# Holding the second half of the split hidden activations in DRAM between the two projection passes, with the input loads and the second pass reordered

A Trainium2 kernel in Tile, reviewed for correctness before it was run.

## The reference

~~~python
import functools
import jax, jax.numpy as jnp
from jax import lax
import numpy as np
D_MODEL = 1024
BATCH = 1
SEQ = 512
DEPTH = 1
DEC_BATCH = 8
DEC_SEQ = 4
PAST_LEN = 1024
PAGE_SIZE = 128
MIX_WIDTH = D_MODEL
HEAD_DIM = 64
RWKV_WIDTH = MIX_WIDTH // 2
RWKV_HEADS = RWKV_WIDTH // HEAD_DIM
ATTN_WIDTH = MIX_WIDTH - RWKV_WIDTH
ATTN_HEADS = ATTN_WIDTH // HEAD_DIM
KV_HEADS = 2
GROUP = ATTN_HEADS // KV_HEADS
DECAY_LORA = 64
AAA_LORA = 64
GATE_LORA = 128
N_RW_COLS = 3 * RWKV_WIDTH + DECAY_LORA + AAA_LORA + GATE_LORA
N_IN_COLS = N_RW_COLS + ATTN_WIDTH + 2 * KV_HEADS * HEAD_DIM
LNX_EPS = 64e-5
WINDOW = 128
ATT_BLOCK = 128
ATTN_SCALE = HEAD_DIM ** -0.5
ROPE_THETA = 500000.0
ROT_DIM = HEAD_DIM // 4
N_META = 16
N_KEYS = 128
N_EXPERTS = N_KEYS * N_KEYS
PEER_HEADS = 8
PEER_TOPK = 16
D_KEY = 256
D_HALF = D_KEY // 2
PEER_BLOCK = 256
NORM_EPS = 1e-5
NEG_INF = -1e30
F32 = jnp.float32
kernel_name = 'hymba_rwkv7_swa_sink_peer_step'
def rmsnorm(x, g):
    xf = x.astype(F32)
    y = xf * lax.rsqrt(jnp.mean(xf * xf, axis=-1, keepdims=True) + NORM_EPS)
    return (y * g.astype(F32)).astype(x.dtype)
def rope_partial(x, pos):
    half = ROT_DIM // 2
    inv_freq = ROPE_THETA ** (-jnp.arange(0, ROT_DIM, 2, dtype=F32) / ROT_DIM)
    ang = pos.astype(F32)[:, None] * inv_freq[None, :]
    cos = jnp.cos(ang)[None, :, None, :]
    sin = jnp.sin(ang)[None, :, None, :]
    xr = x[..., :ROT_DIM].astype(F32)
    x1, x2 = xr[..., :half], xr[..., half:]
    rot = jnp.concatenate([x1 * cos - x2 * sin, x2 * cos + x1 * sin], axis=-1).astype(x.dtype)
    return jnp.concatenate([rot, x[..., ROT_DIM:]], axis=-1)
def sink_probs(scores, mask, sinks):
    s = jnp.where(mask, scores, NEG_INF)
    sk = sinks.astype(F32)[:, :, None, None]
    m = jnp.maximum(jnp.max(s, axis=-1, keepdims=True), sk)
    p = jnp.exp(s - m)
    return p / (jnp.sum(p, axis=-1, keepdims=True) + jnp.exp(sk - m))
def attend_banded(q, k, v, sinks):
    B, L = q.shape[:2]
    front = (-L) % ATT_BLOCK
    n_blk = (L + front) // ATT_BLOCK
    padw = ((0, 0), (front, 0), (0, 0), (0, 0))
    qb = jnp.pad(q, padw).reshape(B, n_blk, ATT_BLOCK, KV_HEADS, GROUP, HEAD_DIM)
    kb = jnp.pad(k, padw).reshape(B, n_blk, ATT_BLOCK, KV_HEADS, HEAD_DIM)
    vb = jnp.pad(v, padw).reshape(B, n_blk, ATT_BLOCK, KV_HEADS, HEAD_DIM)
    prev = lambda t: jnp.pad(t, ((0, 0), (1, 0), (0, 0), (0, 0), (0, 0)))[:, :-1]
    keys = jnp.concatenate([prev(kb), kb], axis=2)
    vals = jnp.concatenate([prev(vb), vb], axis=2)
    qpos = (jnp.arange(L + front) - front).reshape(n_blk, ATT_BLOCK)
    kpos = jnp.concatenate([qpos - ATT_BLOCK, qpos], axis=1)
    dlt = qpos[:, :, None] - kpos[:, None, :]
    mask = (kpos[:, None, :] >= 0) & (dlt >= 0) & (dlt < WINDOW)
    scores = jnp.einsum('bnqkgd,bnskd->bnkgqs', qb, keys).astype(F32) * ATTN_SCALE
    p = sink_probs(scores, mask[None, :, None, None], sinks.reshape(KV_HEADS, GROUP))
    out = jnp.einsum('bnkgqs,bnskd->bnqkgd', p.astype(v.dtype), vals)
    out = out.reshape(B, L + front, ATTN_WIDTH)[:, front:]
    keep = min(WINDOW, L)
    return out, k[:, L - keep:], v[:, L - keep:]
def attend_window(q, k, v, sinks, k_buf, v_buf):
    B, S = q.shape[:2]
    wb = k_buf.shape[1]
    keys = jnp.concatenate([k_buf.astype(k.dtype), k], axis=1)
    vals = jnp.concatenate([v_buf.astype(v.dtype), v], axis=1)
    qpos = PAST_LEN + jnp.arange(S)
    kpos = jnp.concatenate([PAST_LEN - wb + jnp.arange(wb), qpos])
    dlt = qpos[:, None] - kpos[None, :]
    mask = (dlt >= 0) & (dlt < WINDOW)
    qg = q.reshape(B, S, KV_HEADS, GROUP, HEAD_DIM)
    scores = jnp.einsum('bqkgd,bskd->bkgqs', qg, keys).astype(F32) * ATTN_SCALE
    p = sink_probs(scores, mask, sinks.reshape(KV_HEADS, GROUP))
    out = jnp.einsum('bkgqs,bskd->bqkgd', p.astype(v.dtype), vals).reshape(B, S, ATTN_WIDTH)
    return out, keys[:, -wb:], vals[:, -wb:]
def wkv7_scan(r, decay, k, v, a_vec, b_vec, s0):
    def step(S, inp):
        r_t, w_t, k_t, v_t, a_t, b_t = inp
        sa = jnp.einsum('bhij,bhj->bhi', S, a_t)
        S = S * w_t[:, :, None, :] + sa[..., :, None] * b_t[:, :, None, :] + v_t[..., :, None] * k_t[:, :, None, :]
        y = jnp.einsum('bhij,bhj->bhi', S, r_t)
        return S, y
    xs = tuple(jnp.moveaxis(t, 1, 0) for t in (r, decay, k, v, a_vec, b_vec))
    S, ys = lax.scan(step, s0, xs)
    return jnp.moveaxis(ys, 0, 1), S
def rwkv7_time_mix(p, p_prev_row, s0, lp):
    B, T, _ = p.shape
    p_prev = jnp.concatenate([p_prev_row[:, None, :].astype(p.dtype), p[:, :-1]], axis=1)
    m = (p + (p_prev - p) * lp['mu_shift']).astype(F32)
    c = RWKV_WIDTH
    cuts = [c, 2 * c, 3 * c, 3 * c + DECAY_LORA, 3 * c + DECAY_LORA + AAA_LORA]
    xr, xk, xv, xw, xa, xg = jnp.split(m, cuts, axis=-1)
    w = -jax.nn.softplus(-(lp['w0'] + jnp.tanh(xw) @ lp['w_lora_w2'])) - 0.5
    decay = jnp.exp(-jnp.exp(w))
    a = jax.nn.sigmoid(lp['a0'] + xa @ lp['w_lora_a2'])
    g = jax.nn.sigmoid(xg) @ lp['w_lora_g2']
    heads = lambda t: t.reshape(B, T, RWKV_HEADS, HEAD_DIM)
    kk = heads(xk * lp['k_k'])
    kk = kk / jnp.maximum(jnp.sqrt(jnp.sum(kk * kk, axis=-1, keepdims=True)), 1e-12)
    kmod = xk * (1.0 + (a - 1.0) * lp['k_a'])
    r_h, k_h, v_h, a_h = heads(xr), heads(kmod), heads(xv), heads(a)
    y, S = wkv7_scan(r_h, heads(decay), k_h, v_h, -kk, kk * a_h, s0.astype(F32))
    mean = jnp.mean(y, axis=-1, keepdims=True)
    var = jnp.mean(jnp.square(y - mean), axis=-1, keepdims=True)
    y = ((y - mean) * lax.rsqrt(var + LNX_EPS)).reshape(B, T, RWKV_WIDTH) * lp['lnx_w'] + lp['lnx_b']
    y = y + (jnp.sum(r_h * k_h * lp['r_k'], axis=-1, keepdims=True) * v_h).reshape(B, T, RWKV_WIDTH)
    y = y * g
    return y.astype(p.dtype), S
def peer(h, lp):
    shp = h.shape
    t = h.reshape(-1, D_MODEL)
    n = t.shape[0]
    n_blk = -(-n // PEER_BLOCK)
    blocks = jnp.pad(t, ((0, n_blk * PEER_BLOCK - n), (0, 0))).reshape(n_blk, PEER_BLOCK, D_MODEL)
    w_query, sub_keys, eu, ev = lp['w_query'], lp['sub_keys'], lp['expert_u'], lp['expert_v']
    def block(hb):
        q = (hb @ w_query).reshape(PEER_BLOCK, PEER_HEADS, 2, D_HALF).astype(F32)
        s = jnp.einsum('thcd,cnd->thcn', q, sub_keys.astype(F32))
        s1, i1 = lax.top_k(s[:, :, 0], PEER_TOPK)
        s2, i2 = lax.top_k(s[:, :, 1], PEER_TOPK)
        cand = (s1[..., :, None] + s2[..., None, :]).reshape(PEER_BLOCK, PEER_HEADS, PEER_TOPK * PEER_TOPK)
        cidx = (i1[..., :, None] * N_KEYS + i2[..., None, :]).reshape(PEER_BLOCK, PEER_HEADS, PEER_TOPK * PEER_TOPK)
        top, sel = lax.top_k(cand, PEER_TOPK)
        idx = jnp.take_along_axis(cidx, sel, axis=-1).reshape(PEER_BLOCK, PEER_HEADS * PEER_TOPK)
        gate = jax.nn.softmax(top, axis=-1).reshape(PEER_BLOCK, PEER_HEADS * PEER_TOPK)
        pre = jnp.einsum('td,tkd->tk', hb, eu[idx]).astype(F32)
        act = jax.nn.gelu(pre, approximate=False) * gate
        return jnp.einsum('tk,tkd->td', act.astype(hb.dtype), ev[idx])
    out = lax.map(block, blocks).reshape(-1, D_MODEL)[:n]
    return out.reshape(shp)
def trunk_layer(x, pos, prev_h, s0, attend, lp):
    B, T = x.shape[:2]
    h = rmsnorm(x, lp['norm1_g'])
    proj = h @ lp['w_in']
    prev_proj = prev_h.astype(h.dtype) @ lp['w_in'][:, :N_RW_COLS]
    y_rw, s_new = rwkv7_time_mix(proj[..., :N_RW_COLS], prev_proj, s0, lp)
    o = N_RW_COLS
    q = proj[..., o:o + ATTN_WIDTH].reshape(B, T, ATTN_HEADS, HEAD_DIM)
    o += ATTN_WIDTH
    k = proj[..., o:o + KV_HEADS * HEAD_DIM].reshape(B, T, KV_HEADS, HEAD_DIM)
    o += KV_HEADS * HEAD_DIM
    v = proj[..., o:o + KV_HEADS * HEAD_DIM].reshape(B, T, KV_HEADS, HEAD_DIM)
    q = rope_partial(q, pos)
    k = rope_partial(k, pos)
    y_at, k_keep, v_keep = attend(q, k, v, lp['attn_sinks'])
    x = x + jnp.concatenate([y_rw, y_at], axis=-1) @ lp['w_out']
    x = x + peer(rmsnorm(x, lp['norm2_g']), lp)
    return x, (k_keep, v_keep, s_new, h[:, -1])
def setup_inputs(seed: int = 0) -> dict:
    key = jax.random.key(seed)
    ks = jax.random.split(key, 28)
    nrm = lambda k, shp, sc: jax.random.normal(k, shp, F32) * sc
    wb = min(WINDOW, PAST_LEN)
    return {
        'x_prompt': nrm(ks[0], (BATCH, SEQ, D_MODEL), 1.0),
        'x_sample': nrm(ks[1], (DEC_BATCH, DEC_SEQ, D_MODEL), 1.0),
        'cache_k_win': nrm(ks[2], (DEPTH, DEC_BATCH, wb, KV_HEADS, HEAD_DIM), 1.0),
        'cache_v_win': nrm(ks[3], (DEPTH, DEC_BATCH, wb, KV_HEADS, HEAD_DIM), 1.0),
        'state_wkv': nrm(ks[4], (DEPTH, DEC_BATCH, RWKV_HEADS, HEAD_DIM, HEAD_DIM), 0.1),
        'state_shift': nrm(ks[5], (DEPTH, DEC_BATCH, D_MODEL), 1.0),
        'meta_tokens': nrm(ks[6], (N_META, D_MODEL), 1.0),
        'norm1_g': 1.0 + nrm(ks[7], (DEPTH, D_MODEL), 0.02),
        'w_in': nrm(ks[8], (DEPTH, D_MODEL, N_IN_COLS), D_MODEL ** -0.5),
        'mu_shift': jax.random.uniform(ks[9], (DEPTH, N_RW_COLS), F32),
        'w0': jax.random.uniform(ks[10], (DEPTH, RWKV_WIDTH), F32, -6.0, -1.0),
        'w_lora_w2': nrm(ks[11], (DEPTH, DECAY_LORA, RWKV_WIDTH), 0.1),
        'a0': nrm(ks[12], (DEPTH, RWKV_WIDTH), 0.1),
        'w_lora_a2': nrm(ks[13], (DEPTH, AAA_LORA, RWKV_WIDTH), 0.1),
        'w_lora_g2': nrm(ks[14], (DEPTH, GATE_LORA, RWKV_WIDTH), GATE_LORA ** -0.5),
        'k_k': 0.85 + nrm(ks[15], (DEPTH, RWKV_WIDTH), 0.02),
        'k_a': 1.0 + nrm(ks[16], (DEPTH, RWKV_WIDTH), 0.02),
        'r_k': nrm(ks[17], (DEPTH, RWKV_HEADS, HEAD_DIM), 0.1),
        'lnx_w': 1.0 + nrm(ks[18], (DEPTH, RWKV_WIDTH), 0.02),
        'lnx_b': nrm(ks[19], (DEPTH, RWKV_WIDTH), 0.02),
        'attn_sinks': nrm(ks[20], (DEPTH, ATTN_HEADS), 0.5),
        'w_out': nrm(ks[21], (DEPTH, MIX_WIDTH, D_MODEL), MIX_WIDTH ** -0.5),
        'norm2_g': 1.0 + nrm(ks[22], (DEPTH, D_MODEL), 0.02),
        'w_query': nrm(ks[23], (DEPTH, D_MODEL, PEER_HEADS * D_KEY), D_MODEL ** -0.5),
        'sub_keys': nrm(ks[24], (DEPTH, 2, N_KEYS, D_HALF), D_HALF ** -0.5),
        'expert_u': nrm(ks[25], (DEPTH, N_EXPERTS, D_MODEL), D_MODEL ** -0.5),
        'expert_v': nrm(ks[26], (DEPTH, N_EXPERTS, D_MODEL), 0.2),
        'final_norm_g': 1.0 + nrm(ks[27], (D_MODEL,), 0.02),
    }
def reference(x_prompt, x_sample, cache_k_win, cache_v_win, state_wkv, state_shift, meta_tokens, norm1_g, w_in, mu_shift, w0, w_lora_w2, a0, w_lora_a2, w_lora_g2, k_k, k_a, r_k, lnx_w, lnx_b, attn_sinks, w_out, norm2_g, w_query, sub_keys, expert_u, expert_v, final_norm_g):
    B = x_prompt.shape[0]
    meta = jnp.broadcast_to(meta_tokens[None].astype(x_prompt.dtype), (B, N_META, D_MODEL))
    xp = jnp.concatenate([meta, x_prompt], axis=1)
    xs = x_sample
    pos_p = jnp.arange(N_META + x_prompt.shape[1])
    pos_s = PAST_LEN + jnp.arange(x_sample.shape[1])
    new_p = []
    new_s = []
    for l in range(DEPTH):
        lp = dict(norm1_g=norm1_g[l], w_in=w_in[l], mu_shift=mu_shift[l], w0=w0[l], w_lora_w2=w_lora_w2[l],
                  a0=a0[l], w_lora_a2=w_lora_a2[l], w_lora_g2=w_lora_g2[l], k_k=k_k[l], k_a=k_a[l], r_k=r_k[l],
                  lnx_w=lnx_w[l], lnx_b=lnx_b[l], attn_sinks=attn_sinks[l], w_out=w_out[l], norm2_g=norm2_g[l],
                  w_query=w_query[l], sub_keys=sub_keys[l], expert_u=expert_u[l], expert_v=expert_v[l])
        xp, st_p = trunk_layer(xp, pos_p, jnp.zeros((B, D_MODEL), xp.dtype),
                               jnp.zeros((B, RWKV_HEADS, HEAD_DIM, HEAD_DIM), F32), attend_banded, lp)
        xs, st_s = trunk_layer(xs, pos_s, state_shift[l], state_wkv[l],
                               functools.partial(attend_window, k_buf=cache_k_win[l], v_buf=cache_v_win[l]), lp)
        new_p.append(st_p)
        new_s.append(st_s)
    stk = lambda sts, i: jnp.stack([st[i] for st in sts], axis=0)
    y_prompt = rmsnorm(xp, final_norm_g)[:, N_META:]
    y_sample = rmsnorm(xs, final_norm_g)
    return (y_prompt, y_sample,
            stk(new_p, 0), stk(new_p, 1), stk(new_p, 2).astype(state_wkv.dtype), stk(new_p, 3),
            stk(new_s, 0), stk(new_s, 1), stk(new_s, 2).astype(state_wkv.dtype), stk(new_s, 3))
_drawn_inputs = setup_inputs
def setup_inputs(seed=0):
    import zlib
    import numpy as np
    out = dict(_drawn_inputs(seed))
    spreads = {}
    factors = {'k_k': 2.79,
     'lnx_w': 5.57,
     'lnx_b': 5.407,
     'attn_sinks': 8.0,
     'norm2_g': 10.747,
     'final_norm_g': 9.7}
    for name, (base, spread) in spreads.items():
        noise = np.random.default_rng([zlib.crc32(name.encode()), seed]).standard_normal(out[name].shape)
        drawn = base * np.exp(spread * noise) if base else spread * noise
        out[name] = __import__('jax').numpy.asarray(drawn.astype(out[name].dtype))
    for name, factor in factors.items():
        out[name] = (out[name] * factor).astype(out[name].dtype)
    return out
~~~

## The kernel before

This version passed the check below.

Parts that the change does not touch are left out, as marked.

~~~python
from contextlib import ExitStack
import itertools
import numpy as np
import concourse.bass as bass
import concourse.tile as tile
from concourse import mybir
from concourse._compat import with_exitstack
F32 = mybir.dt.float32
I32 = mybir.dt.int32
U32 = mybir.dt.uint32
AF = mybir.ActivationFunctionType
OP = mybir.AluOpType
AX = mybir.AxisListType
PSUM = bass.MemoryType.PSUM
D = 1024
NM = 16
W = 128
NB = 8
NS = 4
HD = 64
NEG = -1e30
DECAY = float(np.exp(-0.5))
SP = 57
NT = 4
GAT = 5
NC = 568
NA = 256
LAG = 2
WST = 3
UV = 5
AHEAD = 280
RATE_G = 0.8
RATE_D = 3.0
LATE = 2
GA = 6
_EARLY = set("m14 pa bt kt AR RW Bn Kn Vn g dx mpa mm".split())
EARLY = 14
XB = 4
HB = 4
CONSTS = 5
ORD = [12, 13, 4, 5, 6, 7, 0, 1, 2, 3, 8, 9, 10, 11, 14, 15, 16, 17, 18, 19]
BF16 = mybir.dt.bfloat16
F32R = mybir.dt.float32r
def _constants():
    s = np.arange(128)[:, None]
# ... lines 46 to 64 left out
    ms = np.tile(ms, (4, 1))
# ... lines 66 to 73 left out
    iota16 = np.tile(np.arange(16), (128, 1))
    first = np.tile([0, 16, 32, 40, 48, 52, 56, 60] + list(range(64, 72)), (128, 1))
# ... lines 76 to 80 left out
    parts = dict(lev=lev, ak=ak, spm=spm, sel=sel, m1=m1, rope=rope, iota16=iota16, first=first,
                 rks=rks, bones=bones, ms=ms, m0=m0, ident=np.eye(128), iota=np.tile(np.arange(128), (128, 1)))
    off, cols = {}, []
    n = 0
    for k, v in parts.items():
        v = np.asarray(v, np.float32)
        off[k] = (n, v.shape[1:])
        cols.append(v.reshape(128, -1))
        n += cols[-1].shape[1]
    return np.ascontiguousarray(np.concatenate(cols, 1)), off
_CONST, _OFF = _constants()
_MSO = _OFF["ms"][0]
def bc(ap, shape):
    return ap.to_broadcast(shape)
@with_exitstack
def hymba_step(ctx, tc, x_prompt, x_sample, cache_k, cache_v, state_wkv, state_shift, meta, norm1_g, w_in, mu, w0,
               w2, a0, a2, g2, k_k, k_a, r_k, lnx_w, lnx_b, sinks, w_out, norm2_g, w_query, sub_keys, eu, ev,
               fin_g, const, y_p, y_s, kw_p, vw_p, wkv_p, sh_p, kw_s, vw_s, wkv_s, sh_s):
    nc = tc.nc
    A, G, T, DM = nc.scalar, nc.gpsimd, nc.tensor, nc.sync
# ... lines 101 to 108 left out
    V = V()
    uid = [0]
    def _t(pool, tag, bufs, shape, dt=F32):
        uid[0] += 1
        return pool.tile(list(shape), dt, tag=tag, name=f"{tag}_{uid[0]}", bufs=bufs)
    dr = ctx.enter_context(tc.tile_pool(name="dr", bufs=1, space=bass.MemoryType.DRAM))
    mscr = dr.tile([20, 128, NC], F32, name="mscr")
    hscr = dr.tile([NT, 128, D], F32, name="hscr")
    xscr = dr.tile([NT, 128, D], F32, name="xscr")
    hscr_s = dr.tile([32, D], F32, name="hscr_s")
    xscr_s = dr.tile([32, D], F32, name="xscr_s")
    sscr = dr.tile([32, 16, 128], F32, name="sscr")
    yscr = dr.tile([128, 8, 128], F32, name="yscr")
    gscr = dr.tile([16, 128, 128, 8], F32, name="gscr")
    gscr2 = dr.tile([128, 4, 128, 8], F32, name="gscr2")
    p0 = ctx.enter_context(tc.tile_pool(name="p0", bufs=1))
    fr = ctx.enter_context(ExitStack())
    cp = fr.enter_context(tc.tile_pool(name="cp", bufs=1))
    def small(n, kind, dt=F32):
        return _t(p0, "s" + kind, 4 if kind in "ABR" else 9 if kind == "C" else 7, [128, 8], dt)[:, 0:n]
    def gat(shape=(128, D)):
        return _t(p0, "gat", GAT, shape)
    def px2():
        return _t(p0, "x2", 1, [128, D])
    def ph2():
        return _t(p0, "h2", 1, [128, D])
    ident = p0.tile([128, 128], F32, name="ident")
    DM.dma_start(ident, const[:, _OFF["ident"][0]:_OFF["ident"][0] + 128])
    cst = cp.tile([128, _MSO], F32, name="cst")
    def C(name):
        o, shp = _OFF[name]
        n = int(np.prod(shp))
        a = cst[:, o:o + n]
# ... lines 142 to 146 left out
    def transpose(out, in_):
        k = in_.shape[0]
        if in_.shape[1] == 128 and len(in_.shape) == 2:
            T.transpose(out, in_, ident[:k, :k])
        else:
            T.matmul(out, in_, ident[:k, :k], start=True, stop=True)
    few = p0.tile([128, 4], F32, name="few")
# ... lines 154 to 156 left out
    def rms(x, out, rows, g, kind="D", junk=None):
# ... lines 158 to 163 left out
        A.mul(a, a, v)
        A.activation(a, a, AF.Identity, scale=-0.5, bias=half3[:rows])
        A.mul(y, y, a)
        V.scalar_tensor_tensor(out, x, y, g[:rows], OP.mult, OP.mult)
    hB = [[_t(p0, *(("gat", GAT) if 2 * g + x < GAT else ("x2", 1)), [128, 3, NC + 2 - NA], F32R) for x in range(2)]
          for g in range(3)]
    def project(blk, wt, ws, p, h, n, own, o, c0):
        DM.dma_start(wt, w_in[0][:, blk * 128:(blk + 1) * 128].rearrange("(k p) c -> p k c", p=128))
        wH, wL = ws
        A.copy(wH, wt)
        V.tensor_tensor(wL, wt, wH.bitcast(F32), OP.subtract)
        for k in range(8):
            H, L = h(k)
            for w, x in ((wH, H), (wH, L), (wL, H)):
                T.matmul(p[:, 0:n], w[:, k, :], x, start=(k == 0 and x is H and w is wH), stop=(k == 7 and w is wL))
        if blk < 14:
            A.mul(own[:, 0:n - 1], p[:, 1:n], om_c[:, blk:blk + 1])
            V.scalar_tensor_tensor(o[:, 0:n - 1], p[:, 0:n - 1], mu_c[:, blk:blk + 1], own[:, 0:n - 1], OP.mult, OP.add)
        else:
            A.copy(o[:, 0:n - 1], p[:, 1:n])
        DM.dma_start(mscr[blk][:, c0:c0 + n - 1], o[:, 0:n - 1])
    bones = C("bones")
    iota16, first = p0.tile([128, 16], F32, name="iota16"), p0.tile([128, 16], F32, name="first")
    for t, c in ((iota16, "iota16"), (first, "first")):
        DM.dma_start(t, const[:, _OFF[c][0]:_OFF[c][0] + 16])
    er = fr.enter_context(tc.tile_pool(name="er", bufs=1, side="right"))
    pe = fr.enter_context(tc.tile_pool(name="pe", bufs=1, space=PSUM, side="right"))
    def st(tag, bufs, shape, dt=F32):
        return _t(er if tag in _EARLY else sb, tag, bufs, shape, dt)
    def ax(shape):
        return st("ax", 3, shape)
    def dx(shape):
        return st("dx", 3, shape)
    side, due = [], [0.0]
    def beside(n):
        due[0] += n
        while side and due[0] >= 1.0:
            due[0] -= 1.0
            if next(side[0], None) is None:
                side.pop(0)
        due[0] = min(due[0], 1.0)
    def pA():
        return _t(pe, "pA", 1, [128, 512])
    def pB():
        return _t(pp, "pB", 2, [128, 512])
    def pC():
        return _t(pp, "pC", 2, [128, 512])
    def pD():
        return _t(pp, "pD", 2, [128, 512])
    def pQ():
        return _t(pe, "pQ", 1, [128, 512])
    def h_transposed(h, rows, put, ps):
        for half in range(2):
            p = ps().rearrange("p (a b) -> p a b", a=4)
# ... lines 218 to 221 left out
    Sst = cp.tile([128, 4, 64], F32, name="Sst")
    Sbd = cp.tile([128, 4, 2, 64], F32, name="Sbd")
    V.memset(Sbd, 0.0)
    def rwkv_prep(c0, n, more=None):
        special, meta_ = n == 40, n == 16
        e = n + 1
        room = [dx([128, D]) for _ in range(3)] if meta_ else None
        pP = pQ if meta_ else pA
        m = (st("mm", 1, [128, 14, 16]) if meta_ else st("m14", 1, [128, 14, 128]))[:, :, 0:n]
# ... lines 231 to 281 left out
        if meta_:
            bt, kt = (room[2][:, o:o + 64].rearrange("p (a b) -> p a b", b=n) for o in (512, 576))
            AR = room[2][:, 640:768].rearrange("p (a c b) -> p a c b", a=4, c=2)
        else:
            bt = st("bt", 1, [128, 4, 128])[:, :, 0:n]
            kt = st("kt", 1, [128, 4, 128])[:, :, 0:n]
            if special:
                own = ax([128, D])
                AR = own[:, 672:992].rearrange("p (a c b) -> p a c b", a=4, c=2)
            else:
                AR = st("AR", 1, [128, 4, 2, 128])
# ... lines 293 to 297 left out
        G.tensor_tensor(bt, kk, a, OP.mult)
        V.tensor_tensor(AR[:, :, 0, :], kk, E1[:, :, 0:n], OP.mult)
        G.tensor_tensor(AR[:, :, 1, :], xr, E1[:, :, 1:e], OP.mult)
        V.tensor_tensor(bt, bt, E2[:, :, 1:e], OP.mult)
        V.tensor_tensor(kt, kt, E2[:, :, 1:e], OP.mult)
# ... lines 303 to 309 left out
        if special:
            RW = st("h2T", 1, [128, 2, 8, 64])
            Bn, Kn, Vn, gn = (st(x, 2 if x == "sco0" else 1, [128, 512]) for x in ("sco0", "sco0", "ce", "sco1"))
        elif meta_:
            RW = room[0].rearrange("p (c h d) -> p c h d", c=2, h=8)
            Bn, Kn, Vn = room[1][:, 0:512], room[1][:, 512:1024], room[2][:, 0:512]
        else:
            RW = st("RW", 1, [128, 2, 8, 64])
            Bn, Kn, Vn, gn = (st(x, 1, [128, 512]) for x in ("Bn", "Kn", "Vn", "g"))
        for src, dst in ((AR[:, :, 0, :], None), (bt, Bn), (kt, Kn), (xv, Vn)):
            p = pP()
            for b in range(4):
                transpose(p[:n, b * 128:(b + 1) * 128], src[:, b, :])
            if dst is None:
                A.mul(RW[:n, 1], p[:n].rearrange("p (h d) -> p h d", h=8), -1.0)
            else:
                A.copy(dst[:n], p[:n])
# ... lines 327 to 333 left out
        else:
            ends = small(8, "A").rearrange("p (a b) -> p a b", b=2)
            V.tensor_copy(ends[:, :, 0:1], E1[:, :, n:e])
            V.tensor_copy(ends[:, :, 1:2], E2[:, :, 0:1])
        return dict(n=n, own=own if special else None, AR=AR, bt=bt, kt=kt, RW=RW, Bn=Bn, Kn=Kn, Vn=Vn, bon=bon, g=gn, ends=ends)
    def wkv_local(r):
        n, AR, bt, kt, RW = r["n"], r["AR"], r["bt"], r["kt"], r["RW"]
        Bn, Kn, Vn = r["Bn"], r["Kn"], r["Vn"]
        special, meta_ = n == 40, n == 16
        pL = pC if meta_ else pB
        def lt(tag, bufs, *shape):
            return st("m" + tag, bufs, [128, *shape, 16]) if meta_ else st(tag, bufs, [128, *shape, 128])[..., 0:n]
        lev = C("lev")
        m_ak = C("spm")[:n] if special else C("ak")[:n, :, 0:n]
        if special:
            ys = ax([128, D])
            Yl = ys[:, 0:512].rearrange("p (a b) -> p a b", b=64)
        elif not meta_:
            Yl = st("Yl", 1, [128, 8, 64])
        LT, RB, X = [], [], []
        for hg in range(2):
            LTa = lt("LT", 2, 4)
            if special:
                RBT = ys[:, 512 + 160 * hg:672 + 160 * hg].rearrange("p (a b) -> p a b", b=n)
            elif not meta_:
                RBT = st("RB", 2, [128, 4, 128])
            for hb in range(2):
                pb = 64 * hb
                AK = lt("AK", 1, 2, 2)
                pb_ = pL()[:, 0:4 * n].rearrange("p (a b c) -> p a b c", a=2, b=2)
                pk_ = pL()[:, 0:4 * n].rearrange("p (a b c) -> p a b c", a=2, b=2)
                for bl in range(2):
                    blk = 2 * hg + bl
                    rhs = AR[pb:pb + 64, blk]
                    T.matmul(pb_[:n, bl].rearrange("p a n -> p (a n)"), bt[pb:pb + 64, blk, :], rhs, start=True, stop=True)
                    T.matmul(pk_[:n, bl].rearrange("p a n -> p (a n)"), kt[pb:pb + 64, blk, :], rhs, start=True, stop=True)
# ... lines 370 to 378 left out
                hs = slice(4 * hg + hb, 4 * hg + hb + 3, 2)
                A.copy(RW[:n, 0, hs, :], pr[:n, 0])
                if not meta_:
                    A.copy(Yl[:n, hs, :], pr[:n, 1])
# ... lines 383 to 389 left out
        def put_level(k, hg, src):
# ... lines 391 to 394 left out
            o = part(X[hg][:n], k, 1)
            V.copy_predicated(o, bc(part(lev[:n, k:k + 1, 0:n].bitcast(U32), k, 1), list(o.shape)), src)
        def some(k):
            m = n if n % 2 ** (k + 1) else n // 2
# ... lines 399 to 402 left out
        for hg in range(2):
            XT = lt("XT", 2, 4)
# ... lines 405 to 407 left out
        for k in range(1, 4 if meta_ else 6):
            xs = []
            for hg in range(2):
# ... lines 411 to 413 left out
                XP = lt("XP", 2, 4)
# ... lines 415 to 426 left out
        if n == 128:
            xs = []
            for hg in range(2):
# ... lines 430 to 432 left out
                XP = st("XP", 2, [128, 4, 128])
# ... lines 434 to 447 left out
        if meta_:
            for hg in range(2):
                pW = pL()[:, 0:256].rearrange("p (a b) -> p a b", a=4)
                for q in range(4):
                    T.matmul(pW[:n, q, :], X[hg][:n, q, :], RW[:n, 0, 4 * hg + q, :], start=True, stop=True)
                A.copy(RW[:n, 0, 4 * hg:4 * hg + 4, :], pW[:n])
            return None
        out = dict(Yl=Yl, RB=RB)
        if special:
            sx = r["own"]
            W2T = sx[:, 512:512 + 4 * n].rearrange("p (a b) -> p a b", a=4)
            for hg in range(2):
                pW = pL()[:, 0:2 * n].rearrange("p (a b) -> p a b", a=2)
                for q in range(4):
                    pb = 64 * (q % 2)
                    T.matmul(pW[pb:pb + 64, q // 2, :], RW[:n, 1, 4 * hg + q, :], X[hg][:n, q, :], start=True, stop=True)
                A.copy(W2T[:, 2 * hg:2 * hg + 2, :], pW)
            out.update(W2T=W2T, U=sx[:, 0:512])
        for hg in range(2):
            pW = pL().rearrange("p (a b) -> p a b", a=4)
            for q in range(4):
                T.matmul(pW[:n, q, :], X[hg][:n, q, :], RW[:n, :, 4 * hg + q, :], start=True, stop=True)
            A.copy(RW[:n, :, 4 * hg:4 * hg + 4, :], pW[:n].rearrange("p a (c d) -> p c a d", c=2))
        if special:
            return out
# ... lines 473 to 489 left out
        M = st("M", 1, [128, 4, 128])
# ... lines 491 to 531 left out
    def wkv_chain(r, l, ycat):
# ... lines 533 to 547 left out
        Y = st("gn", 2, [128, 512])
# ... lines 549 to 574 left out
    def sample_state(r, l, s0T):
# ... lines 576 to 590 left out
        U = l["U"]
# ... lines 592 to 633 left out
    kTA = cp.tile([128, 2, 16 + 512], F32, name="kTA")
    vms = cp.tile([16, 128], F32, name="vms")
# ... lines 636 to 675 left out
    def attend_prompt(i, z, zprev, ycat):
# ... lines 677 to 691 left out
        for g in range(2):
            S = ax([128, 4, 256])[:, :, 0:nk]
# ... lines 694 to 705 left out
            for hp in range(2):
                PT = st("PT", 2, [128, 2, 2, 128])
# ... lines 708 to 731 left out
    def attend_sample(zs, yT):
# ... lines 733 to 762 left out
        for g in range(2):
            pb = 64 * g
            S = ax([128, 1, 1056])
# ... lines 766 to 774 left out
            for half in range(2):
# ... lines 776 to 779 left out
                PT = st("PT", 2, [128, 512])
# ... lines 781 to 787 left out
            PT = st("PT", 2, [32, 128])
            A.copy(PT, p[0:32, 0:128])
            T.matmul(pO[:, 0:64], PT, zs[0:32, 704 + 64 * g:768 + 64 * g], start=False, stop=True)
            O = st("so", 2, [128, 64])
# ... lines 792 to 797 left out
    def weights(w, nb):
        wt = st("wst", WST, [128, 8, 128])
        DM.dma_start(wt, w[0][:, nb * 128:(nb + 1) * 128].rearrange("(k p) c -> p k c", p=128))
        return wt
    def top16(src, vals, idx):
        V.max(vals[:, 0:8], src)
# ... lines 804 to 808 left out
    def mix_and_retrieve(items):
        x2s = []
        for yT, rows, src, xs, hs, dst in items:
            x2 = (dx if rows == 128 else ax)([128, D])[:rows]
            DM.dma_start(x2, src)
            x2s.append(x2)
        for nb in range(8):
            wt = weights(w_out, nb)
            for (yT, rows, *_), x2 in zip(items, x2s):
                p = pD()
                for k in range(8):
                    T.matmul(p[:rows, 0:128], yT[:, k, :], wt[:, k, :], start=(k == 0), stop=(k == 7))
                o = x2[:, nb * 128:(nb + 1) * 128]
                V.tensor_tensor(o, o, p[:rows, 0:128], OP.add)
        g2v = dx([128, D])
        DM.dma_start(g2v, norm2_g[0].partition_broadcast(128))
        junk = items[-1][0].rearrange("p a b -> p (a b)")
        tot = sum(it[1] for it in items)
        h2T = st("h2T", 1, [128, 8, 160])[:, :, 0:tot]
        offs, c0 = [], 0
        for (yT, rows, src, xs, hs, dst), x2 in zip(items, x2s):
# ... lines 830 to 838 left out
            def put(half, p):
                A.copy(h2T[:, 4 * half:4 * half + 4, c0:c0 + rows], p[:, :, 0:rows])
            h_transposed(x2, rows, put, pD)
            offs.append(c0)
            c0 += rows
        for g in range(4):
            scs = [st(f"sco{x}", 2 - x, [128, 4, 128])[:it[1]] for x, it in enumerate(items[::-1])][::-1]
            for j in range(4):
                if j % 2 == 0:
                    ps = pQ().rearrange("p (i j n) -> p i j n", i=2, j=2)
                hc = 4 * g + j
                wt = weights(w_query, hc)
                p = pD()
                for k in range(8):
                    T.matmul(p[:, 0:tot], wt[:, k, :], h2T[:, k, :], start=(k == 0), stop=(k == 7))
                qT = st("qq", 2, [128, 160])[:, 0:tot]
                A.copy(qT, p[:, 0:tot])
                for x, (it, o) in enumerate(zip(items, offs)):
                    T.matmul(ps[:it[1], x, j % 2, :], qT[:, o:o + it[1]], skT[:, hc % 2, :], start=True, stop=True)
                if j % 2:
                    for x, (it, sc) in enumerate(zip(items, scs)):
                        A.copy(sc[:, j - 1:j + 1, :], ps[:it[1], x])
            for it, sc in zip(items, scs):
                if isinstance(it[5], bass.AP):
                    DM.dma_start(it[5][:, 4 * g:4 * g + 4, :], sc)
                else:
                    two_heads(sc, [x[:, 32 * g:32 * g + 32] for x in it[5]], front_tile)
    def front_tile(kind, shape, dt=F32):
        return st(*dict(vals=("vals", 2), idx=("idxu", 2), top=("top", 2), sel=("sel", 2), sm=("hl", 4), cand=("cand", 2),
                        eq=("ce", 1), res=("res", 2), d1=("d1", 2))[kind], shape, dt)
    def two_heads(sc, dst, tile_):
        vals, idx = tile_("vals", [128, 2, 2, 16]), tile_("idx", [128, 2, 2, 16], U32)
# ... lines 871 to 875 left out
        for c0, a0_, na, nb in ((0, 0, 2, 16), (32, 2, 2, 8), (48, 4, 4, 4), (64, 8, 8, 1)):
            G.tensor_tensor(cand[:, :, c0:c0 + na * nb].rearrange("p h (a b) -> p h a b", b=nb),
                            bc(vals[:, :, 0, a0_:a0_ + na].unsqueeze(3), [128, 2, na, nb]),
                            bc(vals[:, :, 1, 0:nb].unsqueeze(2), [128, 2, na, nb]), OP.add)
        def sm(dt=F32):
            return tile_("sm", [128, 2, 16], dt)
        top, sel, d1 = tile_("top", [128, 2, 16]), tile_("sel", [128, 2, 16], U32), tile_("d1", [128, 2, 16])
        for h in range(2):
# ... lines 884 to 900 left out
        res = dst[0:2] if len(dst) == 3 else [tile_("res", [128, 32]) for _ in range(2)]
        for r, tab, pos, op, val in ((res[0], first, pf, OP.is_le, d1), (res[1], iota16, bf, OP.is_equal, idf[:, :, 1, :])):
            eq = tile_("eq", full)
            V.tensor_tensor(eq, bc(tab.unsqueeze(1).unsqueeze(1), full), bc(pos.unsqueeze(3), full), op)
# ... lines 905 to 914 left out
        V.tensor_tensor(gate, gate, bc(rd.unsqueeze(2), [128, 2, 16]), OP.mult)
    def experts(h2, ei, gate, nk, acc, fresh):
        pre = _t(p0, "pre", 1, [128, 128])
        def rows(w, use):
            held = []
# ... lines 920 to 929 left out
        def dot(k, u):
            V.tensor_tensor_reduce(out=u, in0=u, in1=h2, scale=1.0, scalar=0.0, op0=OP.mult, op1=OP.add,
                                   accum_out=pre[:, k:k + 1])
        yield from rows(eu, dot)
        act = _t(p0, "act", 1, [128, 128])
        A.activation(act[:, 0:nk], pre[:, 0:nk], AF.Gelu)
        V.tensor_tensor(act[:, 0:nk], act[:, 0:nk], gate[:, 0:nk], OP.mult)
# ... lines 937 to 946 left out
    def final_g(t):
        G.dma_start(t, fin_g.partition_broadcast(128))
        return t
    def sample_experts():
# ... lines 951 to 966 left out
        finish(xs2, gat(), 32, y_s.rearrange("b s d -> (b s) d"), final_g(gat()))
    def tile_experts(i, ei, ga, h2, x2=None):
        def mk():
            if x2 is None:
# ... lines 971 to 973 left out
        box = [] if x2 is None else [x2]
        yield from experts(h2, ei, ga, 128, mk, False)
        finish(box[0], gat(), 128, y_p[0, 128 * i:128 * i + 128, :], final_g(gat()))
    def load_qk(c0, n):
# ... lines 978 to 987 left out
    def place(c):
        return _t(p0, "ei" + c, 1, [128, 128], I32), _t(p0, "ga" + c, 1, [128, 128])
    plS, pl0, pl1 = place("s"), place("0"), place("1")
    dsel = [[_t(p0, f"dsel{i}{c}", 1, [128, 128]) for c in range(3)] for i in range(2)]
    ycats, zs = {}, {}
    def ycat(i):
        if i not in ycats:
            ycats[i] = ax([128, D])
        return ycats[i]
    locals_ = {}
# ... lines 998 to 1003 left out
    def attend(i):
# ... lines 1005 to 1008 left out
        attend_prompt(i, z, zs.get(i - 1), ycat(i))
    def rest(i, places):
        yT = dx([128, 8, 128])
        def put(half, p):
            A.copy(yT[:, 4 * half:4 * half + 4, :], p)
        h_transposed(ycats[i], 128, put, pC)
        it = [(yT, 128, x_prompt[0, 128 * i:128 * i + 128, :], xscr[i] if i else px2(), hscr[i] if i else None, places)]
        if i == 1:
            it.insert(0, (yTs, 32, x_sample.rearrange("b s d -> (b s) d"), xscr_s, hscr_s, sscr))
        mix_and_retrieve(it)
    preps = {}
    rksel = cp.tile([128, 4, 8], F32, name="rksel")
    lora = cp.tile([128, 512], F32, name="lora")
    g2s = cp.tile([128, 512], F32, name="g2s")
    lnw = cp.tile([128, 512], F32, name="lnw")
    lnb = cp.tile([128, 512], F32, name="lnb")
    snk = cp.tile([128, 8], F32, name="snk")
    snks = cp.tile([128, 2], F32, name="snks")
    skT = p0.tile([128, 2, 128], F32, name="skT")
    d0s = cp.tile([128, SP], F32, name="d0s")
    with ExitStack() as px:
        pj = px.enter_context(tc.tile_pool(name="pj", bufs=1))
        pq = px.enter_context(tc.tile_pool(name="pq", bufs=1, space=PSUM))
        def jps(tag="ps", bufs=6):
            return _t(pq, tag, bufs, [128, 512])
        def jx():
            return _t(pj, "x", XB, [128, D])
        g1 = pj.tile([128, D], F32, name="g1")
        DM.dma_start(g1, norm1_g[0].partition_broadcast(128))
        xS = jx()
        DM.dma_start(xS[0:32, :], x_sample.rearrange("b s d -> (b s) d"))
        DM.dma_start(xS[32:48, :], meta)
        hS = _t(pj, "h", HB, [128, D])
        V.memset(hS[32:64, :], 0.0)
        DM.dma_start(hS[64:72, :], state_shift[0])
        vec = pj.tile([30, 128], F32, name="vec")
        DM.dma_start(vec[0:14, :], mu[0].rearrange("(a p) -> a p", p=128))
        for i, a in enumerate((w0, a0, k_k, k_a)):
            DM.dma_start(vec[14 + 4 * i:18 + 4 * i, :], a[0].rearrange("(a p) -> a p", p=128))
        pv = jps()
        transpose(pv[:, 0:30], vec)
        vecs = cp.tile([128, 30], F32, name="vecs")
        A.copy(vecs, pv[:, 0:30])
        om_c = cp.tile([128, 14], F32, name="om_c")
        V.tensor_scalar(om_c, vecs[:, 0:14], -1.0, 1.0, OP.mult, OP.add)
        mu_c, w0_c, a0_c, kk_c, ka_c = vecs[:, 0:14], vecs[:, 14:18], vecs[:, 18:22], vecs[:, 22:26], vecs[:, 26:30]
        hA = [pj.tile([128, 8, NA], F32R, name=f"hA{x}") for x in "HL"]
        zero = pj.tile([128, 8, 1], F32, name="zero")
        V.memset(zero, 0.0)
        for t in hA:
            V.tensor_copy(t[:, :, 40:41], zero)
        def transposed(h, half, rows):
            p = jps().rearrange("p (a b) -> p a b", a=4)
            for j in range(4):
                k = 4 * half + j
                transpose(p[:, j, 0:rows], h[:rows, k * 128:(k + 1) * 128])
            return p
        def put(src, dst):
            A.copy(dst[0], src)
            V.tensor_tensor(dst[1], src, dst[0].bitcast(F32), OP.subtract)
        def put_tile(i):
            x = jx()
            DM.dma_start(x, x_prompt[0, 128 * i:128 * (i + 1), :])
            h = _t(pj, "h", HB, [128, D])
            rms(x, h, 128, g1)
            if i == 3:
                DM.dma_start(sh_p[0:1, 0, :], h[127:128, :])
            c0 = SP + 128 * i
            for half in range(2):
                p = transposed(h, half, 128)
                n = min(128, NA - c0)
                if n > 0:
                    put(p[:, :, 0:n], [t[:, 4 * half:4 * half + 4, c0:c0 + n] for t in hA])
                o = max(0, NA - 1 - c0)
                for g in range(3):
                    k0, k1 = max(3 * g, 4 * half), min(3 * g + 3, 4 * half + 4)
                    if o < 128 and k0 < k1:
                        c = c0 + o - NA + 1
                        put(p[:, k0 - 4 * half:k1 - 4 * half, o:128],
                            [t[:, k0 - 3 * g:k1 - 3 * g, c:c + 128 - o] for t in hB[g]])
        rms(xS[0:48, :], hS[0:48, :], 48, g1)
        DM.dma_start(sh_s[0], hS[3:32:4, :])
        grp = lambda t: t[:, 0:40].rearrange("p (b f) -> p b f", f=5)
        for half in range(2):
            p = transposed(hS, half, 72)
            for j in range(4):
                t = [x[:, 4 * half + j] for x in hA]
                put(p[:, j, 0:32].rearrange("p (b s) -> p b s", s=4), [grp(x)[:, :, 1:5] for x in t])
                put(p[:, j, 64:72], [grp(x)[:, :, 0] for x in t])
                put(p[:, j, 32:48], [x[:, 41:57] for x in t])
        put_tile(0)
        put_tile(1)
        def parameters():
            DM.dma_start(cst, const[:, 0:_MSO])
            rkr = pj.tile([4, 128], F32, name="rkr")
            DM.dma_start(rkr, r_k[0].rearrange("(a h) d -> a (h d)", h=2))
            pv = jps()
            transpose(pv[:, 0:4], rkr)
            V.tensor_tensor(rksel, C("rks"), bc(pv[:, 0:4].unsqueeze(2), [128, 4, 8]), OP.mult)
            DM.dma_start(lora[0:64, :], w2[0])
            DM.dma_start(lora[64:128, :], a2[0])
            DM.dma_start(g2s, g2[0])
            DM.dma_start(lnw, lnx_w[0].partition_broadcast(128))
            DM.dma_start(lnb, lnx_b[0].partition_broadcast(128))
            DM.dma_start(snk, sinks[0].partition_broadcast(128))
            for hl in range(4):
                DM.dma_start(snks[32 * hl:32 * hl + 32, :],
                             sinks[0].rearrange("(g h) -> h g", g=2)[hl].partition_broadcast(32))
            for c in range(2):
                skr = _t(pj, "skr", 2, [128, 128])
                DM.dma_start(skr, sub_keys[0, c])
                pv = jps()
                transpose(pv[:, 0:128], skr)
                A.copy(skT[:, c, :], pv[:, 0:128])
            V.memset(d0s, 1.0)
            V.memset(d0s[:, 0:45:5], 0.0)
        for n, blk in enumerate(ORD):
            if n in (2, 4):
                put_tile(1 + n // 2)
            if n == CONSTS:
                parameters()
            if n == EARLY:
                preps[0] = rwkv_prep(SP - 1, 128, jps)
            wt = _t(pj, "wst", 4, [128, 8, 128])
            ws = [_t(pj, f"w{x}", 2, [128, 8, 128], F32R) for x in "HL"]
            project(blk, wt, ws, jps(), lambda k: [t[:, k, :] for t in hA], NA, _t(pj, "own", 2, [128, NA]),
                    _t(pj, "po", 3, [128, NA]), 0)
    sb = fr.enter_context(tc.tile_pool(name="sb", bufs=1))
    pp = fr.enter_context(tc.tile_pool(name="pp", bufs=1, space=PSUM))
    def meta_wkv():
        r = rwkv_prep(40, 16)
        wkv_local(r)
        meta_state(r)
    def meta_keys():
        zM = qkv_nat(load_qk(40, 16), 16, 5)
        DM.dma_start(vms, zM[:, 704:832])
        pk = pC()
        for v_ in range(2):
            transpose(pk[:, 64 * v_:64 * v_ + 16], zM[:, 512 + 64 * v_:640 + 64 * v_])
        A.copy(kTA[:, :, 0:16], pk[:, 0:128].rearrange("p (a b) -> p a b", a=2)[:, :, 0:16])
    ycats[0] = ax([128, D])
    def sample_wkv():
        s0T = sample_s0()
        r = rwkv_prep(0, 40)
        l = wkv_local(r)
        ycS = sample_state(r, l, s0T)
        p = pC().rearrange("p (a b) -> p a b", a=4)
        for j in range(4):
            transpose(p[:, j, 0:40], ycS[0:40, 128 * j:128 * j + 128])
        for j in range(4):
            A.copy(yTs[:, j, :].rearrange("p (b s) -> p b s", s=4),
                   p[:, j, 0:40].rearrange("p (b f) -> p b f", f=5)[:, :, 0:4])
    def project_rest():
        n = NC + 2 - NA
        for blk in range(20):
            wt = st("h2T", 1, [128, 8, 128])
            ws = [st("wst", WST, [128, 8, 128], F32R),
                  st("wst", WST, [128, 8, 128], F32R) if blk % 2 else _t(p0, "h2", 1, [128, 8, 128], F32R)]
            project(blk, wt, ws, pD(), lambda k: [t[:, k % 3, :] for t in hB[k // 3]], n, st("ce", 1, [128, n]),
                    st("sco0", 2, [128, n]), NA - 1)
    yTs = st("yTs", 1, [128, 8, 32])
    gather_mark = []
    def first_gathers():
        side.append(tile_experts(0, *pl0, *held))
        gather_mark.append(len(marks))
    def sample_heads():
        sc = st("sco0", 2, [128, 4, 128])
        for kg in range(4):
            DM.dma_start(sc[32 * kg:32 * kg + 32], sscr[:, 4 * kg:4 * kg + 4, :])
        two_heads(sc, [x[:, 0:32] for x in plS], front_tile)
        side.append(sample_experts())
    meta_keys()
    attend(0)
    meta_wkv()
    local(0)
    wkv_chain(*locals_[0], ycat(0))
    project_rest()
    rest(0, pl0)
    sample_wkv()
    first_gathers()
    zS = qkv_nat(sample_qk(), 32, 4)
    recur(1)
    attend_sample(zS, yTs)
    attend(1)
    rest(1, dsel[0])
    sample_heads()
    recur(2)
    attend(2)
    rest(2, dsel[1])
    recur(3)
    attend(3)
    yT3 = dx([128, 8, 128])
    def put(half, p):
        A.copy(yT3[:, 4 * half:4 * half + 4, :], p)
    h_transposed(ycats[3], 128, put, pC)
    DM.dma_start(yscr, yT3)
    pz = pC()
    for blk in range(4):
        transpose(pz[0:64, 128 * blk:128 * blk + 128], Sst[:, blk, :])
# ... lines 1208 to 1217 left out
    def one_hot_table():
        iot = dt_("aL", 2, [128, 128])
        DM.dma_start(iot, const[:, _OFF["iota"][0]:_OFF["iota"][0] + 128])
        its = dt_("vL", 2, [128, 128, 8], BF16)
        A.copy(its, bc(iot.unsqueeze(2), [128, 128, 8]))
        return its, iot
    def gates(its, sel, ps, put):
        i1T, i2T, gaT = sel
        its, iot = its
        ib = dt_("aH", 2, [128, 2, 128], BF16)
        for c, x in enumerate((i1T, i2T)):
            A.copy(ib[:, c], x)
        for n, t8 in enumerate(range(0, 128, 8)):
            ob = dt_("uL", 2, [128, 128, GA], BF16)
            o0, o1 = dt_("uH", 2, [128, 8, 128]), dt_("vH", 2, [128, 8, 128])
# ... lines 1233 to 1246 left out
    ND = 256
    dn = ctx.enter_context(tc.tile_pool(name="dn", bufs=1))
    dp = ctx.enter_context(tc.tile_pool(name="dp", bufs=1, space=PSUM))
    def dt_(tag, bufs, shape, dt=F32):
        return _t(dn, tag, bufs, shape, dt)
    def dps():
        return _t(dp, "w", 4, [128, 512])
    hH = dn.tile([128, 8, ND], F32R, name="dhH")
    hL = dn.tile([128, 8, ND], F32R, name="dhL")
# ... lines 1256 to 1266 left out
    acc = [dp.tile([128, 2, ND], F32, name=f"acc{c}", bufs=1) for c in range(4)]
# ... lines 1268 to 1312 left out
    gA, gB = dt_("gA", 1, [128, 32, 128]), dn.tile([128, 64, 128], F32, name="gB")
# ... lines 1314 to 1321 left out
    def keep(t, p):
# ... lines 1323 to 1328 left out
        if t % 64 == 60:
            DM.dma_start(gscr2[:, :, t - 60:t + 4, :], sg[0])
    def late_tile(kind, shape, dt=F32):
        return dt_("l" + kind, 6 if kind == "sm" else 1 if kind == "eq" else 2, shape, dt)
    def late():
        x2 = dt_("lx", 1, [128, D])
        DM.dma_start(x2, x_prompt[0, 384:512, :])
        yT = dt_("ly", 1, [128, 8, 128])
        DM.dma_start(yT, yscr)
        def weights_of(w, n):
            wt = dt_("uv", UV, [128, 8, 256])
            DM.dma_start(wt, w[0][:, 256 * n:256 * n + 256].rearrange("(k p) c -> p k c", p=128))
            return wt
        for n in range(4):
            wt = weights_of(w_out, n)
            p = dps()[:, 0:256]
            for k in range(8):
                T.matmul(p, yT[:, k, :], wt[:, k, :], start=(k == 0), stop=(k == 7))
            o = x2[:, 256 * n:256 * n + 256]
            V.tensor_tensor(o, o, p, OP.add)
            yield True
        gj = dt_("uv", UV, [128, 2, D])
        DM.dma_start(gj[:, 0], norm2_g[0].partition_broadcast(128))
        DM.dma_start(xscr[3], x2)
        rms(x2, x2, 128, gj[:, 0], "E", gj[:, 1])
        yield True
        h2T = dt_("ly", 1, [128, 8, 128])
        def put(half, p):
            A.copy(h2T[:, 4 * half:4 * half + 4, :], p)
        h_transposed(x2, 128, put, dps)
        yield True
        for g in range(4):
            sc = dt_("lsc", 1, [128, 4, 128])
            for j0 in (0, 2):
                wt = weights_of(w_query, 2 * g + j0 // 2)
                for j in range(2):
                    p = dps()
                    for k in range(8):
                        T.matmul(p[:, 0:128], wt[:, k, 128 * j:128 * j + 128], h2T[:, k, :], start=(k == 0), stop=(k == 7))
                    qT = dt_("lq", 1, [128, 128])
                    A.copy(qT, p[:, 0:128])
# ... lines 1370 to 1423 left out
_INS = ['x_prompt', 'x_sample', 'cache_k_win', 'cache_v_win', 'state_wkv', 'state_shift', 'meta_tokens', 'norm1_g',
        'w_in', 'mu_shift', 'w0', 'w_lora_w2', 'a0', 'w_lora_a2', 'w_lora_g2', 'k_k', 'k_a', 'r_k', 'lnx_w', 'lnx_b',
        'attn_sinks', 'w_out', 'norm2_g', 'w_query', 'sub_keys', 'expert_u', 'expert_v', 'final_norm_g']
_OUTS = [(1, 512, 1024), (8, 4, 1024), (1, 1, 128, 2, 64), (1, 1, 128, 2, 64), (1, 1, 8, 64, 64), (1, 1, 1024),
         (1, 8, 128, 2, 64), (1, 8, 128, 2, 64), (1, 8, 8, 64, 64), (1, 8, 1024)]
def kernel(**inputs):
# ... lines 1430 to 1433 left out
    for name in _INS:
        a = np.ascontiguousarray(inputs[name])
        arrays[f"in_{name}_dram"] = a
        args.append(nc.dram_tensor(f"in_{name}_dram", a.shape, mybir.dt.from_np(a.dtype), kind="ExternalInput").ap())
    arrays["in_const_dram"] = _CONST
    args.append(nc.dram_tensor("in_const_dram", _CONST.shape, F32, kind="ExternalInput").ap())
    for i, shape in enumerate(_OUTS):
        args.append(nc.dram_tensor(f"out_{i}_dram", shape, F32, kind="ExternalOutput").ap())
# ... lines 1442 to 1446 left out
~~~

## The change

The transposed, high/low-split activations for the later prompt columns no longer sit in the expert-gather slots until the second projection pass. They are copied to a DRAM scratch tile once all four prompt tiles are normalised, and `project_rest` loads them back into the general `ax` and `dx` buffers. This lets `rest(0, pl0)` run before `project_rest`, whose weight staging moves to the `AR` and `RW` slots. The first prompt tiles are also fetched earlier, and two small constant loads move later, to shorten the start.

~~~diff
--- before.py
+++ after.py
@@ -181,20 +181,19 @@
             V.scalar_tensor_tensor(o[:, 0:n - 1], p[:, 0:n - 1], mu_c[:, blk:blk + 1], own[:, 0:n - 1], OP.mult, OP.add)
         else:
             A.copy(o[:, 0:n - 1], p[:, 1:n])
         DM.dma_start(mscr[blk][:, c0:c0 + n - 1], o[:, 0:n - 1])
+    hB_dram = dr.tile([6, 128, 3, NC + 2 - NA], F32, name="hBs")
     bones = C("bones")
     iota16, first = p0.tile([128, 16], F32, name="iota16"), p0.tile([128, 16], F32, name="first")
-    for t, c in ((iota16, "iota16"), (first, "first")):
-        DM.dma_start(t, const[:, _OFF[c][0]:_OFF[c][0] + 16])
     er = fr.enter_context(tc.tile_pool(name="er", bufs=1, side="right"))
     pe = fr.enter_context(tc.tile_pool(name="pe", bufs=1, space=PSUM, side="right"))
     def st(tag, bufs, shape, dt=F32):
         return _t(er if tag in _EARLY else sb, tag, bufs, shape, dt)
-    def ax(shape):
-        return st("ax", 3, shape)
-    def dx(shape):
-        return st("dx", 3, shape)
+    def ax(shape, dt=F32):
+        return st("ax", 3, shape, dt)
+    def dx(shape, dt=F32):
+        return st("dx", 3, shape, dt)
     side, due = [], [0.0]
     def beside(n):
         due[0] += n
         while side and due[0] >= 1.0:
@@ -1032,13 +1031,16 @@
         def jps(tag="ps", bufs=6):
             return _t(pq, tag, bufs, [128, 512])
         def jx():
             return _t(pj, "x", XB, [128, D])
-        g1 = pj.tile([128, D], F32, name="g1")
-        DM.dma_start(g1, norm1_g[0].partition_broadcast(128))
         xS = jx()
         DM.dma_start(xS[0:32, :], x_sample.rearrange("b s d -> (b s) d"))
         DM.dma_start(xS[32:48, :], meta)
+        xin = [jx() for _ in range(2)]
+        for i, x in enumerate(xin):
+            DM.dma_start(x, x_prompt[0, 128 * i:128 * (i + 1), :])
+        g1 = pj.tile([128, D], F32, name="g1")
+        DM.dma_start(g1, norm1_g[0].partition_broadcast(128))
         hS = _t(pj, "h", HB, [128, D])
         V.memset(hS[32:64, :], 0.0)
         DM.dma_start(hS[64:72, :], state_shift[0])
         vec = pj.tile([30, 128], F32, name="vec")
@@ -1066,10 +1068,11 @@
         def put(src, dst):
             A.copy(dst[0], src)
             V.tensor_tensor(dst[1], src, dst[0].bitcast(F32), OP.subtract)
         def put_tile(i):
-            x = jx()
-            DM.dma_start(x, x_prompt[0, 128 * i:128 * (i + 1), :])
+            x = xin[i] if i < 2 else jx()
+            if i >= 2:
+                DM.dma_start(x, x_prompt[0, 128 * i:128 * (i + 1), :])
             h = _t(pj, "h", HB, [128, D])
             rms(x, h, 128, g1)
             if i == 3:
                 DM.dma_start(sh_p[0:1, 0, :], h[127:128, :])
@@ -1099,8 +1102,10 @@
         put_tile(0)
         put_tile(1)
         def parameters():
             DM.dma_start(cst, const[:, 0:_MSO])
+            for t, c in ((iota16, "iota16"), (first, "first")):
+                DM.dma_start(t, const[:, _OFF[c][0]:_OFF[c][0] + 16])
             rkr = pj.tile([4, 128], F32, name="rkr")
             DM.dma_start(rkr, r_k[0].rearrange("(a h) d -> a (h d)", h=2))
             pv = jps()
             transpose(pv[:, 0:4], rkr)
@@ -1124,8 +1129,12 @@
             V.memset(d0s[:, 0:45:5], 0.0)
         for n, blk in enumerate(ORD):
             if n in (2, 4):
                 put_tile(1 + n // 2)
+            if n == 5:
+                for g in range(3):
+                    for x in range(2):
+                        DM.dma_start(hB_dram[2 * g + x], hB[g][x].bitcast(F32))
             if n == CONSTS:
                 parameters()
             if n == EARLY:
                 preps[0] = rwkv_prep(SP - 1, 128, jps)
@@ -1159,13 +1168,17 @@
             A.copy(yTs[:, j, :].rearrange("p (b s) -> p b s", s=4),
                    p[:, j, 0:40].rearrange("p (b f) -> p b f", f=5)[:, :, 0:4])
     def project_rest():
         n = NC + 2 - NA
+        hR = [[(ax, dx)[x]([128, 3, n], F32R) for x in range(2)] for g in range(3)]
+        for g in range(3):
+            for x in range(2):
+                DM.dma_start(hR[g][x].bitcast(F32), hB_dram[2 * g + x])
         for blk in range(20):
-            wt = st("h2T", 1, [128, 8, 128])
+            wt = st("AR", 1, [128, 8, 128])
             ws = [st("wst", WST, [128, 8, 128], F32R),
-                  st("wst", WST, [128, 8, 128], F32R) if blk % 2 else _t(p0, "h2", 1, [128, 8, 128], F32R)]
-            project(blk, wt, ws, pD(), lambda k: [t[:, k % 3, :] for t in hB[k // 3]], n, st("ce", 1, [128, n]),
+                  st("wst", WST, [128, 8, 128], F32R) if blk % 2 else st("RW", 1, [128, 8, 128], F32R)]
+            project(blk, wt, ws, pD(), lambda k: [t[:, k % 3, :] for t in hR[k // 3]], n, st("ce", 1, [128, n]),
                     st("sco0", 2, [128, n]), NA - 1)
     yTs = st("yTs", 1, [128, 8, 32])
     gather_mark = []
     def first_gathers():
@@ -1181,10 +1194,10 @@
     attend(0)
     meta_wkv()
     local(0)
     wkv_chain(*locals_[0], ycat(0))
+    rest(0, pl0)
     project_rest()
-    rest(0, pl0)
     sample_wkv()
     first_gathers()
     zS = qkv_nat(sample_qk(), 32, 4)
     recur(1)
~~~

## The check

The check is the build for the chip, then a run in the instruction-level simulator with its race detector on. The run must end, and the outputs must be finite and agree with the reference within bounds. The ways it can end:

A. it passes
B. a data race: two accesses to the same memory (SBUF, PSUM or DRAM) that nothing orders, a PSUM bank conflict among them
C. a semaphore race: a wait that different increments can meet, or an increment or clear that is not ordered with a wait and can change what the wait sees
D. deadlock or hang: instructions wait on each other for ever, whether the build finds the cycle, the simulator stops, or the run times out
E. NaN or inf turns up in an output or on the way
F. wrong values: finite, but they differ from the reference by more than the check allows
G. a read of memory that was never written or still holds another tile's data, or an access out of bounds
H. the build refuses the kernel: no space, an operand or instruction that the hardware rules do not allow, or a check of the builder such as low-precision accumulation
I. the chip stops the program with an error

## The review, before the run

**Order of the spill.** `put_tile(2)` and `put_tile(3)` run at n = 2 and n = 4, and the copy to `hB_dram` is issued at n = 5. The columns written to `hB` are:
- tile 0: none, since o = 198
- tile 1: 0..57
- tile 2: 58..185
- tile 3: 186..313

All 314 columns are therefore covered before the spill. Tile tracks the write-to-read dependency through the DRAM tile.

**Rows of the spill: the least trusted place.** Each `hB` tile is `[128, 3, NC + 2 - NA]`, so three groups of three give nine k rows, but D = 1024 has only eight. The writer uses `k0, k1 = max(3 * g, 4 * half), min(3 * g + 3, 4 * half + 4)`. For g = 2 this gives k = 6 and 7 only, which are rows 0 and 1. Row 2 of `hB[2][0]` and of `hB[2][1]` is never written. No memset covers it, and `put` is the only writer.

The old version never read that row, because `t[:, k % 3, :] for t in hB[k // 3]` with k ≤ 7 stops at row 1 of group 2. The new `DM.dma_start(hB_dram[2 * g + x], hB[g][x].bitcast(F32))` reads all three rows. For g = 2 that is 128 × 314 words of untouched SBUF per tile.

These are the first tiles in the fifth `gat` slot and in the `x2` slot, so the bytes hold the simulator's NaN fill rather than old data. The reload carries the row on into `hR[2][x]`. The matmuls still skip it, so the outputs would be right if the DMA read were tolerated. A simulator that rejects the read stops at n = 5, in the first spill for g = 2.

**Slots.**
- `hR` takes three `ax` and three `dx` tiles, all of their slots. `ycats[0]` has its last read in `rest(0)`. The `yT`, `x2` and `g2v` tiles of `rest(0)` are also finished. First-write order equals creation order per tag for the `hR` tiles. No cycle found.
- An `hR` tile needs 942 words, and both tags already hold 1024 or more.
- `AR` and `RW` have one slot each of 1024 words, matching `[128, 8, 128]`. `preps[0]` is done with them after `wkv_chain`. Prep 1 needs columns past 255, so it follows `project_rest`.
- `h2` is live from `rest(0)` to the first gathers. `project_rest` no longer uses it, which is necessary in the new order.
- `x2` is free for `px2()` once the spill has read it.
- `jx` has four slots for `xS`, two `xin` tiles and later tiles. The fifth waits for `xS`, which is read early.

**Data order.** `rest(0)` needs only tile 0, with columns up to 184, all from the first pass. `sample_wkv` needs columns 0..40. `recur(1)` comes after `project_rest`. `iota16` and `first` are loaded in `parameters()`, before any `two_heads`.

**PSUM.** `pD` receives 314 fp32 columns, within one bank, with the start and stop flags unchanged.

**Layout and dtype.** The DRAM slice and the tile are both `[128, 3, 314]`. The bitcast on both sides keeps this a plain fp32 copy, so SP may issue it; the Trainium skill page "DMA: Bandwidth & Descriptors" makes casting DMAs SWDGE only. The bits were already rounded by the original F32R writes, so the numerics do not change. A smaller doubt is whether the builder wants an F32R-typed writer for an F32R matmul operand. The `zero` tile copied into `hA`, where a memset would do, hints at some such limit, but no line shown settles it.

**Races.** Every new access is on a tracked tile, and no semaphores are written by hand.

Chances: A 23%, B 2%, C 1%, D 5%, E 13%, F 2%, G 36%, H 17%, I 1%.

Forecast: G.

## The result

The version read memory that it had not written, or went out of bounds.

~~~text
RuntimeError: Attempt to read data for sbuf tensor gat_5_84 (id: 13) accessed memory that's partially uninitialized
~~~

## The repair

A later version passed the same check. Against the failing version:

~~~diff
--- before.py
+++ after.py
@@ -1127,19 +1127,19 @@
                 A.copy(skT[:, c, :], pv[:, 0:128])
             V.memset(d0s, 1.0)
             V.memset(d0s[:, 0:45:5], 0.0)
         for n, blk in enumerate(ORD):
             if n in (2, 4):
                 put_tile(1 + n // 2)
             if n == 5:
                 for g in range(3):
                     for x in range(2):
-                        DM.dma_start(hB_dram[2 * g + x], hB[g][x].bitcast(F32))
+                        DM.dma_start(hB_dram[2 * g + x][:, 0:min(3, 8 - 3 * g)], hB[g][x][:, 0:min(3, 8 - 3 * g)].bitcast(F32))
             if n == CONSTS:
                 parameters()
             if n == EARLY:
                 preps[0] = rwkv_prep(SP - 1, 128, jps)
             wt = _t(pj, "wst", 4, [128, 8, 128])
             ws = [_t(pj, f"w{x}", 2, [128, 8, 128], F32R) for x in "HL"]
             project(blk, wt, ws, jps(), lambda k: [t[:, k, :] for t in hA], NA, _t(pj, "own", 2, [128, NA]),
                     _t(pj, "po", 3, [128, NA]), 0)
     sb = fr.enter_context(tc.tile_pool(name="sb", bufs=1))
@@ -1166,19 +1166,19 @@
             transpose(p[:, j, 0:40], ycS[0:40, 128 * j:128 * j + 128])
         for j in range(4):
             A.copy(yTs[:, j, :].rearrange("p (b s) -> p b s", s=4),
                    p[:, j, 0:40].rearrange("p (b f) -> p b f", f=5)[:, :, 0:4])
     def project_rest():
         n = NC + 2 - NA
         hR = [[(ax, dx)[x]([128, 3, n], F32R) for x in range(2)] for g in range(3)]
         for g in range(3):
             for x in range(2):
-                DM.dma_start(hR[g][x].bitcast(F32), hB_dram[2 * g + x])
+                DM.dma_start(hR[g][x][:, 0:min(3, 8 - 3 * g)].bitcast(F32), hB_dram[2 * g + x][:, 0:min(3, 8 - 3 * g)])
         for blk in range(20):
             wt = st("AR", 1, [128, 8, 128])
             ws = [st("wst", WST, [128, 8, 128], F32R),
                   st("wst", WST, [128, 8, 128], F32R) if blk % 2 else st("RW", 1, [128, 8, 128], F32R)]
             project(blk, wt, ws, pD(), lambda k: [t[:, k % 3, :] for t in hR[k // 3]], n, st("ce", 1, [128, n]),
                     st("sco0", 2, [128, n]), NA - 1)
     yTs = st("yTs", 1, [128, 8, 32])
     gather_mark = []
     def first_gathers():
~~~

## Which parts matter

Each of these was run through the same check:

- only the part of the repair at lines 1136 to 1136 (from `DM.dma_start(hB_dram[2 * g + x], hB[g][x].bitcast(F32))`) of the failing version: produced NaN or inf ("NonfiniteError: hBs_86 has 40192 nan elements, 33.33333333333333%")
- only the part of the repair at lines 1175 to 1175 (from `DM.dma_start(hR[g][x].bitcast(F32), hB_dram[2 * g + x])`) of the failing version: read memory that it had not written, or went out of bounds, as before

## Why

**The fault.** Each `hB` tile has the shape `[128, 3, NC + 2 - NA]`, which is `[128, 3, 314]`. Three groups of three give nine row slots, but the hidden width of 1024 divided by 128 gives only eight rows `k`. The only writer shown is `put_tile`, with `k0, k1 = max(3 * g, 4 * half), min(3 * g + 3, 4 * half + 4)`. For `g = 2`, `half = 0` gives an empty range (6 to 4). `half = 1` gives `k` = 6 and 7, which are rows 0 and 1. Row 2 of `hB[2][0]` and of `hB[2][1]` is therefore never written.

Before the change this did no harm. The matmuls take `t[:, k % 3, :] for t in hB[k // 3]` with `k` up to 7, so they stop at row 1 of group 2. The change added a reader that takes the whole tile: `DM.dma_start(hB_dram[2 * g + x], hB[g][x].bitcast(F32))`.

**How the message comes about.** The spill copies the tiles of `g = 0` and `g = 1`, which are fully written by n = 5. At `g = 2`, `x = 0` it reads three rows, of which two are written, so the tool says "partially uninitialized". The tile named `gat_5_84` fits `hB[2][0]`:
- `2 * g + x < GAT` puts the first five `hB` tiles under the tag `gat` and the sixth under `x2`.
- The fifth is `g = 2`, `x = 0`.
- The partial run calls the DRAM tile `hBs_86`. That leaves exactly one number, 85, for the `x2` tile created between the two.

**The repair.** `min(3, 8 - 3 * g)` is 3, 3 and 2 for the three groups, so both copies stop at the last row that exists. The runs show that both edits are needed:
- With only the reload limited, the spill still reads row 2, and the failure is the same as before.
- With only the spill limited, row 2 of two DRAM entries is never written and the reload reads it. The tool reports 40192 NaN in `hBs_86`, 33.33%. That is 128 × 314 = 40192 out of 128 × 3 × 314 = 120576, one row of three in one entry. This matches a single reload of one `g = 2` entry. The two bad rows counted over the whole DRAM tile would be 80384 of 723456, about 11%.

This is a cure and not a silenced check. Nothing copies the absent row any more, and nothing needs it: `hR` is read with the same `k % 3` and `k // 3` indexing.

**What has nothing to do with it.** The repair leaves the rest of the change as it was, and that version passes. This covers:
- the early `xin` loads and the later `iota16` and `first` loads
- `rest(0, pl0)` before `project_rest()`
- staging in `AR` and `RW`
- `hR` in all the `ax` and `dx` slots
- the F32 bitcast on both sides of the DMA

**Not settled.** The same kind of gap gave an "uninitialized" error in SBUF and a `NonfiniteError` in DRAM, and nothing shown explains the difference. Zeroing row 2 of the two `g = 2` tiles instead would also give every copied byte a writer, at the price of useless traffic (not run).

## On a chip

By the code, the results would not be harmed: the extra row would carry whatever bytes lay in SBUF out to DRAM and back, and no matmul reads row 2 of group 2. The cost would be needless DMA traffic. This rests on the kernel's indexing alone, since no chip run is shown.

## The review in hindsight

The review was right in both cause and letter. The deciding step was to compare the capacity of the split, three groups of three, with the eight rows that exist, and to work out the writer's bounds at the last group: "For g = 2 this gives k = 6 and 7 only". It then set that against the new reader, which takes the whole tile, and placed the stop "in the first spill for g = 2". The named tile, `gat_5_84`, agrees, and its figure of 128 × 314 words is exactly the 40192 of the partial run.

Two doubts diluted the forecast. G got only 36%, with A at 23%, although the review had shown that no writer covers the row. What it left open was whether the simulator tolerates a DMA that reads such bytes. It also gave H 17%, partly over an F32R matmul operand loaded through an F32 bitcast. The repaired version keeps that construct and passes.

## What to carry to other kernels

When a tile that was consumed by index gains a whole-tile copy, compare what its writers cover with its full shape, especially the last group of an uneven split such as 8 rows in groups of 3. Unwritten padding that no consumer touched becomes a read of unwritten memory as soon as a spill moves it. Limit both directions of the spill: here, limiting only the store moved the failure to the reload from DRAM, and limiting only the reload left it where it was.
